# A change to a kernel

A Trainium2 kernel in Tile. Each change is traced through the code before it is run; then its result is given, and at the end why.

## The inputs

From the reference program:

~~~python
D_MODEL = 1024
BATCH = 1
SEQ = 512
DEPTH = 1
PLE_DIM = 256
D_FF = 2816
N_HEADS = 8
N_KV_HEADS = 2
HEAD_DIM = 64
HEADS_PER_GROUP = N_HEADS // N_KV_HEADS
NSA_WIDTH = N_HEADS * HEAD_DIM
KV_WIDTH = N_KV_HEADS * HEAD_DIM
S5_WIDTH = D_MODEL - NSA_WIDTH
S5_GROUP = 16
S5_GROUPS = S5_WIDTH // S5_GROUP
S5_STATE = 64
CMP_LEN = 32
CMP_STRIDE = 16
CMP_HIDDEN = 256
SEL_BLOCK = 64
SEL_TOPK = 16
WINDOW = 512
Q_BLOCK = 128
ROPE_THETA = 10000.0
RMS_EPS = 1e-6
NEG = -1e30
BIG = 1e9
IN_COLS = NSA_WIDTH + 6 * KV_WIDTH + 3 * N_HEADS + S5_WIDTH
kernel_name = "hybrid_nsa_s5_macaron_block"
~~~

The reference program's inputs, by name, type and shape:

~~~text
x: float32 [1, 512, 1024]
p: float32 [1, 1, 512, 256]
norm_ffn1: float32 [1, 1024]
ffn1_w1: float32 [1, 1024, 2816]
ffn1_w3: float32 [1, 1024, 2816]
ffn1_w2: float32 [1, 2816, 1024]
norm_mix: float32 [1, 1024]
w_in: float32 [1, 1024, 1816]
cmp_pe_k: float32 [1, 32, 64]
cmp_pe_v: float32 [1, 32, 64]
cmp_wk1: float32 [1, 2048, 256]
cmp_wk2: float32 [1, 256, 64]
cmp_wv1: float32 [1, 2048, 256]
cmp_wv2: float32 [1, 256, 64]
s5_a_re: float32 [1, 32, 64]
s5_a_im: float32 [1, 32, 64]
s5_log_dt: float32 [1, 32]
s5_b_re: float32 [1, 32, 64, 16]
s5_b_im: float32 [1, 32, 64, 16]
s5_c_re: float32 [1, 32, 16, 64]
s5_c_im: float32 [1, 32, 16, 64]
s5_d: float32 [1, 32, 16]
s5_w_glu: float32 [1, 512, 512]
s5_b_glu: float32 [1, 512]
w_out: float32 [1, 1024, 1024]
norm_ffn2: float32 [1, 1024]
ffn2_w1: float32 [1, 1024, 2816]
ffn2_w3: float32 [1, 1024, 2816]
ffn2_w2: float32 [1, 2816, 1024]
norm_ple: float32 [1, 1024]
w_ple_gate: float32 [1, 1024, 1024]
w_ple: float32 [1, 256, 1024]
norm_final: float32 [1024]
~~~

## The kernel

This version passes the check below. Parts that the changes do not touch are left out, as marked.

~~~python
import math
from contextlib import ExitStack, nullcontext
import numpy as np
import concourse.bass as bass
import concourse.tile as tile
from concourse import mybir
from concourse._compat import with_exitstack
F32 = mybir.dt.float32
FR = mybir.dt.float32r
BF = mybir.dt.bfloat16
I32 = mybir.dt.int32
AF = mybir.ActivationFunctionType
OP = mybir.AluOpType
AX = mybir.AxisListType
D_MODEL = 1024
SEQ = 512
PLE_DIM = 256
D_FF = 2816
KT = D_MODEL // 128
FT_N = D_FF // 128
CHUNKS = [range(0, 6), range(6, 12), range(12, 17), range(17, 22)]
UNIT = 1024
NEG = -1e30
MAGIC = 12582912.0
LOG2E = 1.4426950408889634
NG = 32
GC = 4
NCH = NG // GC
def _ffn_order():
    order = []
    for c, fl in enumerate(CHUNKS):
        order.append(("up", fl[0]))
        if c:
            order.append(("down", c - 1))
        order.extend(("up", f) for f in fl[1:])
    order.append(("down", len(CHUNKS) - 1))
    return order
FFN_ORDER = _ffn_order()
def _unit_widths():
    w = []
    def ffn():
        for kind, i in FFN_ORDER:
            w.extend([UNIT, UNIT] if kind == "up" else [UNIT] * len(CHUNKS[i]))
    ffn()
    w.extend([UNIT] * 12)
    w.extend([840, 840, 560])
    w.extend([UNIT] * 8)
    w.extend([UNIT] * 2)
    w.extend([UNIT] * 8)
    w.extend([UNIT] * 2)
    ffn()
    w.extend([UNIT] * 8)
    return w
UNIT_W = _unit_widths()
UNIT_OFF = np.concatenate([[0], np.cumsum(UNIT_W)]).tolist()
@with_exitstack
def block_kernel(ctx: ExitStack, tc: tile.TileContext, a: dict, out: bass.AP):
    nc = tc.nc
    V, S, G, PE = nc.vector, nc.scalar, nc.gpsimd, nc.tensor
    PS = bass.MemoryType.PSUM
    pers = ctx.enter_context(tc.tile_pool(name="pers", bufs=1, side="right"))
    ring = ctx.enter_context(tc.tile_pool(name="ring", bufs=1, side="right"))
    psum = ctx.enter_context(tc.tile_pool(name="psum", bufs=2, space=PS))
    dram = ctx.enter_context(tc.tile_pool(name="dram", bufs=1, space=bass.MemoryType.DRAM))
    def pad(pool, n):
        if n:
            pool.tile([128, n // 4], F32, name="pad", bufs=1)
    def bank(tag, shape=(128, 512), dt=F32):
        return psum.tile(list(shape), dt, tag=tag, name="ps_" + tag)
    h = pers.tile([128, KT, SEQ], F32, name="h")
    pad(pers, PADS[0])
    xv = a["xT"].rearrange("(k p) t -> p k t", p=128)
    gains = pers.tile([128, 4, KT], F32, name="gains")
    raws, loads = {}, {}
    def load_unit(i, q, parts=None):
        w = UNIT_W[i]
        raw = ring.tile([128, UNIT], F32, tag="raw", name="raw", bufs=4)
        src = a["wpack"][128 * UNIT_OFF[i]:128 * UNIT_OFF[i + 1]]
        raws[i] = raw
        if parts is None:
            loads[i] = q.dma_start(raw[:, :w], src.rearrange("(p c) -> p c", c=w))
            return None
        src = src.rearrange("(n p c) -> n p c", p=128, n=len(parts))
        return [lambda c=c, i=i: q.dma_start(raw[:, c], src[i]) for i, c in enumerate(parts)]
    PARTS = [slice(i * 256, i * 256 + 256) for i in range(UNIT // 256)]
    w0, w1 = (load_unit(i, nc.sync, PARTS) for i in range(2))
    nc.scalar.dma_start(gains, a["gains"])
    for k in range(KT):
        if k % 2 == 0:
            w0[k // 2]()
        nc.sync.dma_start(h[:, k, :], xv[:, k, :])
        if k % 2 == 0:
            w1[k // 2]()
    load_unit(2, nc.sync)
    load_unit(3, nc.sync)
    ident = pers.tile([128, 128], F32, name="ident")
    nc.sync.dma_start(ident, a["ident"])
    identb = pers.tile([128, 128], BF, name="identb")
    G.tensor_copy(identb, ident)
    onesr = pers.tile([128, 128], FR, name="ones")
    ones = onesr.bitcast(F32)
    G.memset(ones, 1.0)
    pinned = tc.keep_in_program_order
    def mm(o, lhsT, rhs, start, stop, **kw):
        return PE.matmul(o, lhsT, rhs, start=start, stop=stop, **kw)
    unit_i = [0]
    wz = ring.tile([128, UNIT], FR, tag="hi", name="wz", bufs=3)[:, :SEQ // 2].bitcast(BF)
    V.memset(wz, 0.0)
    cold = bank("D")
    for i in range(COLD):
        pinned(mm(cold, wz[:, :128], wz, True, True))
    def unit(raw_only=False, keep=None, q=nc.scalar, after=None, at=None):
        i = unit_i[0] if at is None else at
        if at is None:
            unit_i[0] += 1
        w = UNIT_W[i]
        if i not in raws:
            load_unit(i, q)
        raw = raws.pop(i)
        if raw_only:
            return raw
        return split(raw, (slice(0, w),), keep, after)
    def free(i):
        return i
    def split_parts(raw, parts, keep=None, after=None, kept=free):
        pool, n = (keep, 5) if keep else (ring, 3)
        hi = pool.tile([128, UNIT], FR, tag="hi", name="hi", bufs=n)
        lo = pool.tile([128, UNIT], FR, tag="lo", name="lo", bufs=n)
        for c in parts:
            p, q = S.copy(hi[:, c], raw[:, c]), None
            with tc.issue_after(after.ins) if after else nullcontext():
                q = V.tensor_tensor(lo[:, c], raw[:, c], hi[:, c].bitcast(F32), OP.subtract)
            kept(p), kept(q)
            yield hi, lo
    def split(raw, parts=(slice(0, UNIT),), keep=None, after=None, kept=free):
        return list(split_parts(raw, parts, keep, after, kept))[-1]
    def mm3(o, wh, wl, xh, xl, first, last, kept=free):
        kept(mm(o, wh, xh, first, False))
        kept(mm(o, wh, xl, False, False))
        kept(mm(o, wl, xh, False, last))
    xpool = ctx.enter_context(tc.tile_pool(name="xpool", bufs=1))
    npool = ctx.enter_context(tc.tile_pool(name="npool", bufs=1, side="right"))
    class Norm:
        def __init__(self, gi, pool):
            self.gi = gi
            self.xh = pool.tile([128, KT, SEQ], FR, tag="xh", name="xh")
            self.xl = pool.tile([128, KT, SEQ], FR, tag="xl", name="xl")
            self.acc = npool.tile([128, SEQ], F32, tag="acc", name="acc", bufs=1)
        def split_k(self, k):
            g = gains[:, self.gi, k:k + 1]
            p = self.scaled = S.activation(self.xh[:, k, :], h[:, k, :], AF.Copy, scale=g)
            self.last = V.scalar_tensor_tensor(self.xl[:, k, :], h[:, k, :], g, self.xh[:, k, :].bitcast(F32),
                                               OP.mult, OP.subtract)
            return p, self.last
        def square(self, k, adder, tmp=None):
            if k == 0:
                return S.activation(self.acc, h[:, k, :], AF.Square)
            else:
                sq = tmp(k) if tmp else npool.tile([128, SEQ], F32, tag="sq", name="sq", bufs=1)
                S.activation(sq, h[:, k, :], AF.Square)
                if k == 1 and self.gi in WIDE:
                    adder.scalar_tensor_tensor(self.acc, self.acc, D_MODEL / 128 * 1e-6, sq, OP.add, OP.add)
                else:
                    adder.tensor_tensor(self.acc, self.acc, sq, OP.add)
        def feed(self, k):
            self.split_k(k)
            self.square(k, V)
        def quarter(self, r, c):
            return [[x[:, 4 * r + k, 256 * c:256 * c + 256] for x in (self.xh, self.xl)] for k in range(4)]
        def finish(self, pin=False):
            ah, al, t = (npool.tile([128, SEQ], d, tag=g, name=n, bufs=1)
                         for g, n, d in (("dg", "ah", FR), ("sq", "al", FR), ("dg", "nw", F32)))
            y = self.rb = npool.tile([128, SEQ], F32, tag="rb", name="rb", bufs=1)
# ... lines 174 to 185 left out
    class Scaled(Norm):
        def __init__(self, gi, pool):
            self.gi = gi
            self.acc = npool.tile([128, SEQ], F32, tag="acc", name="acc", bufs=1)
        def feed(self, k):
            self.square(k, V)
        def spread(self, tmp, xpool, pool, pb):
            self.rb = pb
            self.xh, self.xl = (xpool.tile([128, KT, SEQ], FR, tag=n, name=n) for n in ("xh", "xl"))
            xs = [tmp() for _ in range(KT // 2)]
            def row(k):
                return xs[k // 2][:, k % 2]
            def scale(k):
                pinned(V.scalar_tensor_tensor(row(k), h[:, k, :], gains[:, self.gi, k:k + 1], pb, OP.mult, OP.mult))
                S.copy(self.xh[:, k], row(k))
# ... lines 201 to 206 left out
            def quarter(r, c, i):
                return xs[2 * r + i][:, :, 256 * c:256 * c + 256]
            def combine(n, a, b, op):
                t = tmp().rearrange("p a (b c) -> p (a b) c", c=256)
                with tc.issue_after(self.last.ins):
                    for i in range(2):
                        V.tensor_tensor(t[:, 2 * i:2 * i + 2], a(i), b(i), op)
                hi = pool.tile([128, 4, 256], FR, name=f"sh{n}")
                lo = pool.tile([128, 4, 256], FR, name=f"sl{n}")
                S.copy(hi, t)
                V.tensor_tensor(lo, t, hi.bitcast(F32), OP.subtract)
                return [(hi[:, k], lo[:, k]) for k in range(4)], lambda i: t[:, 2 * i:2 * i + 2]
# ... lines 219 to 224 left out
    def rsqrt_rows(parts, nb, pin=False, beside=None):
        steps = rsqrt_steps(parts, nb, pin, beside=beside)
        next(steps)
        return next(steps)
    def rsqrt_steps(parts, nb, pin=False, pin_last=False, beside=None):
# ... lines 230 to 235 left out
        ms, ri, t = (npool.tile([128, 4], F32, tag=n, name=n, bufs=2)[:, :nb] for n in ("ms", "ri", "nt"))
# ... lines 237 to 246 left out
        dg = npool.tile([128, 4, 128], FR if split_rows else F32, tag="dg", name="dg")[:, :nb]
        if split_rows:
            rh, rl = (npool.tile([128, 4], d, tag=n, name=n, bufs=1) for n, d in (("rh", FR), ("rl", F32)))
            dl = npool.tile([128, 4, 128], FR, tag="sq", name="dl", bufs=1)
# ... lines 251 to 270 left out
    def dump_h():
        for k in range(KT):
            nc.sync.dma_start(out.rearrange("(k p) t -> p k t", p=128)[:, k, :], h[:, k, :])
    negh = pers.tile([128, 4], F32, name="negh")
    G.memset(negh, -0.5)
    def ffn(nrm, done, pools, plain, bg=None, first=None):
        wait = next(bg) if bg else None
        fast = bg is None
        with ExitStack() as fctx:
            hp, fp, cp, xp = pools
            hid, ahead = {}, []
            def hidden(f, t3):
                hq = hp.tile([128, 2, SEQ], FR, tag="hq", name="hq")
                hh, hl = hq[:, 0], hq[:, 1]
                if fast or f >= plain:
                    S.copy(hh, t3)
                else:
                    V.tensor_copy(hh, t3)
                V.tensor_tensor(hl, t3, hh.bitcast(F32), OP.subtract)
                hid[f] = (hh, hl)
            def up_fast(f):
                r0 = unit(True).rearrange("p (b c) -> p b c", b=2)
                r1 = unit(True).rearrange("p (b c) -> p b c", b=2)
                u0 = split(r0.rearrange("p b c -> p (b c)"))
                s13 = cp.tile([128, 2, 512], F32, tag="s13", name="s13", bufs=1)
                V.tensor_tensor(s13, r0, r1[:, 0:1].to_broadcast([128, 2, 512]), OP.add)
                made = []
                u1 = split(s13.rearrange("p b c -> p (b c)"), kept=made.append)
                aa = xp.tile([128, 2, 512], FR, tag="aa", name="aa")
                ah, al = aa[:, 0], aa[:, 1]
                with tc.issue_after(made[0].ins):
                    S.copy(ah, r1[:, 1])
                V.tensor_tensor(al, r1[:, 1], ah.bitcast(F32), OP.subtract)
                s24 = cp.tile([128, 2, 512], F32, tag="s24", name="s24", bufs=1)
                V.tensor_tensor(s24[:, 0], s13[:, 1], r0[:, 0], OP.add)
                V.tensor_tensor(s24[:, 1], s24[:, 0], r1[:, 1], OP.add)
                made2 = []
                u2 = split(s24.rearrange("p b c -> p (b c)"), kept=made2.append)
                zx, zy, zz = bank("A"), bank("B"), bank("D")
                lo, hi = slice(0, 256), slice(256, 512)
                def product(o, w, half, x, first):
                    for k in range(4):
                        sl = slice(512 * half + k * 128, 512 * half + (k + 1) * 128)
                        for i, (a_, b_) in enumerate(((0, 0), (0, 1), (1, 0))):
                            mm(o, w[a_][:, sl], x[k][b_], first and k + i == 0, k == 3 and i == 2,
                               skip_group_check=True)
                def copied(n, o):
                    t = cp.tile([128, 256], F32, tag=n, name=n)
                    S.copy(t, o)
                    return t
                product(zx[:, lo], u0, 0, nrm.quarter(0, 0), True)
                p1 = copied("p1", zx[:, lo])
                product(zz[:, hi], u0, 1, nrm.t[3], True)
                p = {}
                def seventh():
                    product(zy[:, lo], u1, 0, nrm.t[2], True)
                    p[7] = copied("p7", zy[:, lo])
                def fifth():
                    product(zz[:, lo], u1, 1, nrm.t[0], False)
                    p[5] = copied("p5", zz[:, lo])
                for step in (fifth, seventh) if fast and f == plain else (seventh, fifth):
                    step()
                p7, p5 = p[7], p[5]
                product(zx[:, lo], (ah, al), 0, nrm.quarter(1, 0), False)
                product(zy[:, lo], u2, 0, nrm.t[1], False)
                product(zz[:, lo], u2, 1, nrm.quarter(1, 1), False)
                t1 = fp.tile([128, SEQ], F32, tag="t1", name="t1")
                t3 = fp.tile([128, SEQ], F32, tag="t3", name="t3")
                e = cp.tile([128, 256], F32, tag="e", name="e")
                with tc.issue_after(made2[0].ins):
                    S.activation(t1[:, lo], zx[:, lo], AF.Silu)
                V.tensor_tensor(e, zy[:, lo], p1, OP.subtract)
                V.tensor_tensor(t1[:, hi], p7, e, OP.subtract)
                V.tensor_tensor(t3[:, hi], e, p5, OP.subtract)
                V.tensor_tensor(t1[:, hi], t1[:, hi], zz[:, lo], OP.add)
                V.tensor_tensor(t3[:, lo], e, zz[:, hi], OP.add)
                S.activation(t1[:, hi], t1[:, hi], AF.Silu)
                V.tensor_tensor(t3, t1, t3, OP.mult)
                hidden(f, t3)
                paced(t3)
            def paced(t3):
                if bg and wait is not None:
                    state["step"] = pace.tile([128, 1], F32, tag="step", name="step", bufs=3)
                    V.tensor_copy(state["step"], t3[:, 0:1])
            def renorm(k):
                row = k, k + KT // 2
                xs = [fp.tile([128, SEQ], F32, tag=n, name="xr") for n in ("t1", "t3")]
                raw = ring.tile([128, 2, SEQ], F32, tag="raw", name="xraw", bufs=4)
                for i, k_ in enumerate(row):
                    nc.sync.dma_start(raw[:, i], xv[:, k_, :])
                for i, (k_, t) in enumerate(zip(row, xs)):
                    V.scalar_tensor_tensor(t, raw[:, i], gains[:, nrm.gi, k_:k_ + 1], nrm.rb, OP.mult, OP.mult)
                    S.copy(nrm.xh[:, k_, :], t)
                    V.tensor_tensor(nrm.xl[:, k_, :], t, nrm.xh[:, k_, :].bitcast(F32), OP.subtract)
                c = slice(0, 256), slice(256, 512)
                t = xp.tile([128, 4, 256], F32, tag="aa", name="xt")
                sums = [xp.tile([128, 4, 256], FR, name=f"{n}{k}") for n in ("sh", "sl")]
                for i in range(4):
                    nrm.t[i].append([x[:, i] for x in sums])
                V.tensor_tensor(t[:, 0], xs[0][:, c[0]], xs[0][:, c[1]], OP.subtract)
                V.tensor_tensor(t[:, 1], xs[1][:, c[1]], t[:, 0], OP.add)
# ... lines 372 to 375 left out
            def up_pair():
                w00, w01, w10 = (unit(after=a_) for a_ in (None, nrm.last, nrm.last))
                z = [[bank("A"), bank("B")] for _ in range(2)]
                def part(f, j, w, k, i):
                    sl = slice(k * 128, (k + 1) * 128)
                    x_ = (nrm.xh, nrm.xl, nrm.xh)[i]
                    pinned(mm(z[f][j], w[i // 2][:, sl], x_[:, k, :], k + i == 0, k == KT - 1 and i == 2))
                def row(fs, k):
                    for f, j, w, n in ((0, 0, w00, 3), (0, 1, w01, 2), (1, 0, w10, 2)):
                        for i in range(n if f in fs else 0):
                            part(f, j, w, k, i)
                for fs, k in [((0,), 0), ((0,), 1), ((1,), 0), ((1,), 1)] + [((0, 1), k) for k in range(2, KT)]:
                    row(fs, k)
                w11 = unit()
                for f, j, w in ((0, 1, w01), (1, 0, w10)):
                    for k in range(KT):
                        part(f, j, w, k, 2)
                gate(0, z[0])
                for k in range(KT):
                    for i in range(3):
                        part(1, 1, w11, k, i)
                gate(1, z[1])
            def gate(f, z):
                t1 = fp.tile([128, SEQ], F32, tag="t1", name="t1")
                t3 = fp.tile([128, SEQ], F32, tag="t3", name="t3")
                S.activation(t1, z[0], AF.Silu)
                V.tensor_tensor(t3, t1, z[1], OP.mult)
                hidden(f, t3)
                paced(t3)
            def up(f):
# ... lines 406 to 409 left out
                wu = first if f == 0 and first else [ahead.pop() if ahead else unit(), unit()]
                z = [bank("C"), bank("C")] if f == 2 else [bank("A"), bank("B")]
                both = [(j, k) for j in range(2) for k in range(KT)]
                if f == 0:
                    both = [(j, k) for k in range(KT) for j in range(2)]
                for j, k in both:
                    sl = slice(k * 128, (k + 1) * 128)
                    mm3(z[j], wu[j][0][:, sl], wu[j][1][:, sl], nrm.xh[:, k, :], nrm.xl[:, k, :],
                        k == 0, k == KT - 1, pinned if f == 0 and first else free)
                if f == 0:
                    ahead.append(split(unit(True), kept=pinned))
                    p = pinned(nrm.square(0, V))
                    with tc.issue_after(p.ins):
                        for k in range(1, KT):
                            nrm.square(k, V, lambda k: fp.tile([128, SEQ], F32, tag=("t1", "t3")[k % 2], name="sq"))
                if not hasattr(nrm, "rb"):
                    nrm.finish()
                    state["rb"] = nrm.copied.ins
                if f > RENORM:
                    return gate(f, z)
                t1 = fp.tile([128, SEQ], F32, tag="t1", name="t1")
                t3 = fp.tile([128, SEQ], F32, tag="t3", name="t3")
                V.tensor_tensor(t1, z[0], nrm.rb, OP.mult)
                S.activation(t1, t1, AF.Silu)
                V.tensor_tensor(t3, z[1], nrm.rb, OP.mult)
                V.tensor_tensor(t3, t1, t3, OP.mult)
                hidden(f, t3)
                paced(t3)
            def down(fl, last, between=None):
                n = len(fl)
                o = {}
                order = [(m, j) for m in range(KT) for j in range(n)]
                if last:
                    order = [(m, j) for m in range(2) for j in range(n - 1)] + [(m, n - 1) for m in range(2)]
                    order += [(m, j) for m in range(2, KT) for j in range(n)]
                us = {}
                for m, j in order:
                    if j == 0:
                        o[m] = bank("C")
                    i, q = divmod(m * n + j, 8)
                    if i not in us:
                        us[i] = unit()
                    sl = slice(q * 128, (q + 1) * 128)
                    mm3(o[m], us[i][0][:, sl], us[i][1][:, sl], *hid[fl[j]], j == 0, j == n - 1,
                        pinned if last and m < 2 else free)
                    if j < n - 1:
                        continue
                    V.scalar_tensor_tensor(h[:, m, :], o[m], 0.5, h[:, m, :], OP.mult, OP.add)
                    if last:
                        done(m)
                    if between and m % 2 == 0:
                        between(m // 2)
            for kind, i in FFN_ORDER:
                if kind == "up":
                    up(i)
                    for _ in range(4):
                        if wait is not None and i >= wait:
                            wait = next(bg, None)
                else:
                    if bg and i == 1:
                        xp, cp = xp(fctx)
                    down(CHUNKS[i], i == len(CHUNKS) - 1, renorm if bg and i == 1 else None)
    s5i = dram.tile([128, NG, 256], F32, tag="s5i", name="s5i")
    fd, cd, sd = (s5i[:, :, i:j] for i, j in ((0, 128), (128, 192), (192, 256)))
    s5o = dram.tile([128, NG, 256], F32, tag="s5o", name="s5o")
    md, gd = (s5o[:, :, i:j] for i, j in ((0, 128), (128, 256)))
    r8 = pers.tile([128, NG], F32, name="r8")
    def s5_constants(sp, late_pool):
        yield 3
        if True:
            def paced(by=None):
                seen = late_pool.tile([128, 1], F32, tag="seen", name="seen")
                return tc.issue_after(G.tensor_copy(seen, state["step"] if by is None else by).ins)
            def t32(name, n=1):
                return sp.tile([128, n, NG], F32, name=name) if n > 1 else sp.tile([128, NG], F32, name=name)
            def late(dst, src):
                with tc.issue_after(loads[7].ins):
                    nc.scalar.dma_start(dst, src)
            prm = t32("prm", 3)
            late(prm, a["s5_prm"])
            bx = sp.tile([128, 2, NG, 16], F32, tag="bx", name="bx")
            late(bx, a["s5_b"])
            cx = sp.tile([128, 2, NG, 16], F32, name="cx")
            late(cx, a["s5_c"])
            dk = sp.tile([16, NG], F32, name="dk")
            late(dk, a["s5_dT"])
            sgn = late_pool.tile([128, 2], F32, name="sgn")
# ... lines 497 to 499 left out
            def exp(dst, src, w):
                xc, kk, f, p = (sp.tile([128, w], F32, tag=f"ex{i}", name=f"ex{i}") for i in range(4))
                ii = sp.tile([128, w], I32, tag="exi", name="exi")
# ... lines 503 to 514 left out
            PI = (3.140625, 9.67502593994140625e-4, 1.50995798977e-7)
            def reduce_pi(x, k, ph, mult):
                V.tensor_scalar(k, ph, 1.0 / (mult * math.pi), MAGIC, OP.mult, OP.add)
                V.tensor_scalar(k, k, -MAGIC, None, OP.add)
                src = ph
                for c in PI:
                    V.scalar_tensor_tensor(x, k, -c * mult, src, OP.mult, OP.add)
                    src = x
# ... lines 523 to 533 left out
            J = 9
            ph, px, kk, z = t32("ph", J), t32("px", J), t32("pk", J), t32("pz", J)
            sn, cs = (late_pool.tile([128, J, NG], F32, name=n) for n in ("sn", "cs"))
# ... lines 537 to 594 left out
            dd = sp.tile([16, NG, 16], F32, name="dd")
            V.tensor_tensor(dd, ident[:16, None, :16].to_broadcast([16, NG, 16]),
                            dk[:, :, None].to_broadcast([16, NG, 16]), OP.mult)
            b2 = sp.tile([128, 2, NG, 16], F32, name="b2")
            bt = sp.tile([128, NG, 16], F32, tag="bt", name="bt")
            def bc(t):
                return t[:, :, None].to_broadcast([128, NG, 16])
# ... lines 602 to 610 left out
            zz = late_pool.tile([128, 1, 112], F32, tag="zz", name="zz")
# ... lines 612 to 616 left out
            ft = sp.tile([128, NG, 8, 16], F32, tag="big0", name="ft")
# ... lines 618 to 627 left out
            fs = late_pool.tile([128, NG, 128], F32, tag="big1", name="fs")
# ... lines 629 to 634 left out
            gt = sp.tile([128, NG, 9, 16], F32, tag="big0", name="gt")
            cp = sp.tile([128, NG, 16], F32, name="cp")
            ct = sp.tile([128, NG, 16], F32, tag="bt", name="ct")
# ... lines 638 to 650 left out
            kt = late_pool.tile([16, NG, 128], F32, tag="big1", name="kt")
# ... lines 652 to 666 left out
            tcs = late_pool.tile([128, 2, NG, 64], F32, tag="big1", name="tcs")
            tc_, ts_ = tcs[:, 0], tcs[:, 1]
            w1 = late_pool.tile([128, NG, 32], F32, tag="bx", name="w1")
# ... lines 670 to 673 left out
            for j in range(6):
# ... lines 675 to 680 left out
                dr, di = tc_[:, :, n:2 * n], ts_[:, :, n:2 * n]
                t = w1[:, :, 0:n]
                with paced():
                    G.tensor_tensor(t, si, bi, OP.mult)
# ... lines 685 to 693 left out
    pace = ctx.enter_context(tc.tile_pool(name="pace", bufs=1, side="right"))
    def feed_next(gi, pool=xpool, kind=Norm):
        def done(m):
            if m == 0:
                state["n"] = kind(gi, pool)
            state["n"].feed(m)
        return done
    n1 = Norm(0, xpool)
    steps = [split_parts(unit(True), PARTS, kept=pinned) for _ in range(2)]
    first = [None, None]
    for k in range(KT):
        if k % 2 == 0:
            first[0] = next(steps[0])
        for p in n1.split_k(k):
            pinned(p)
        if k % 2 == 0:
            first[1] = next(steps[1])
    with ExitStack() as f1:
        hp1 = f1.enter_context(tc.tile_pool(name="hid", bufs=7, reuse_waits="tile"))
        pad(pace, PADS[4])
        fp1 = f1.enter_context(tc.tile_pool(name="ffn", bufs=2, side="right", reuse_waits="tile"))
        s5d = f1.enter_context(tc.tile_pool(name="s5d", bufs=1, side="right", reuse_waits="tile"))
        s5c = ExitStack()
        sp = s5c.enter_context(tc.tile_pool(name="s5c", bufs=1, side="right", reuse_waits="tile"))
        def combos(fctx):
            s5c.close()
            n1.t = [], [], [], []
            pool = fctx.enter_context(tc.tile_pool(name="sums", bufs=1, reuse_waits="tile"))
            pad(pool, XSHIFT)
            beside = fctx.enter_context(tc.tile_pool(name="combos", bufs=1, reuse_waits="tile"))
            pad(beside, 512 - XSHIFT)
            return pool, beside
        bg = s5_constants(sp, s5d)
        ffn(n1, feed_next(1), (hp1, fp1, None, combos), PLAIN[0], bg, first)
        for _ in bg:
            pass
# ... lines 730 to 733 left out
    ud = dram.tile([4, 8, 128, 64], F32, tag="ud", name="ud")
    qd = dram.tile([2, 128, 2, SEQ], F32, tag="qd", name="qd")
    kd = dram.tile([128, 2, SEQ], F32, tag="kd", name="kd")
    kcd = dram.tile([64, 2, SEQ], F32, tag="kcd", name="kcd")
    vcd = dram.tile([2, 64, SEQ], F32, tag="vcd", name="vcd")
    def mixer(ctx):
        mp = ctx.enter_context(tc.tile_pool(name="mix", bufs=1, reuse_waits="tile"))
        KA = mp.tile([128, 4, SEQ], FR, name="KA")
        KB = mp.tile([128, 4, SEQ], FR, name="KB")
        VL = mp.tile([128, 4, 4, 128], FR, name="VL")
        VLc = mp.tile([128, 2, 128], FR, name="VLc")
        KAc = mp.tile([128, 192], FR, name="KAc")
        ind = mp.tile([128, 128], FR, name="ind")
        pad(mp, 128)
        gp1 = mp.tile([128, 4, 24], F32, name="gp1")
        maskq = mp.tile([128, 128], BF, name="maskq")
        maskk = mp.tile([128, 128], BF, name="maskk")
        cmq = mp.tile([128, 4, 32], BF, name="cmq")
        for dst, n in ((maskq, "maskq"), (maskk, "maskk"), (cmq, "cmaskq"), (ind[64:128], "ind")):
            G.dma_start(dst, a[n])
        sel = mp.tile([48, 8], F32, name="sel")
        nc.sync.dma_start(sel, a["sel"])
        orow = mp.tile([48, 3], F32, name="orow")
        nc.sync.dma_start(orow, a["orow"])
        pe = mp.tile([128, 2, 16], F32, name="pe")
        nc.sync.dma_start(pe, a["pe"])
        w2 = mp.tile([128, 2, 2, 64], F32, name="w2")
        nc.sync.dma_start(w2, a["cmp_w2"])
        bglu = mp.tile([128, 4], F32, name="bglu")
        nc.sync.dma_start(bglu, a["b_glu"])
        zero = mp.tile([128, 1], F32, name="zero")
        pad(mp, PADS[1])
        G.memset(zero, 0.0)
        tp = ctx.enter_context(tc.tile_pool(name="tmp", bufs=1, reuse_waits="tile"))
        s5x = ExitStack()
        s5w = s5x.enter_context(tc.tile_pool(name="s5w", bufs=2, reuse_waits="tile"))
        def fills():
            for br in range(2):
                V.tensor_copy(KB[64:112, 2 * br:2 * br + 2, :],
                              orow[:, br + 1:br + 2, None].to_broadcast([48, 2, SEQ]))
            V.tensor_scalar(bglu, bglu, 0.5, None, OP.mult)
            V.tensor_copy(VLc.rearrange("p g d -> p (g d)"), zero[:, 0:1].to_broadcast([128, 256]))
            V.tensor_copy(KAc, zero[:, 0:1].to_broadcast([128, 192]))
        at = {}
# ... lines 778 to 781 left out
        def proj(name, tag="A", beside=None):
            wu = unit(at=next(at[name]))
            o = bank(tag)
            for k in range(KT):
                sl = slice(k * 128, (k + 1) * 128)
                for j, (w_, x_) in enumerate(((0, nm.xh), (0, nm.xl), (1, nm.xh))):
                    p = mm(o, wu[w_][:, sl], x_[:, k, :], k + j == 0, k == KT - 1 and j == 2)
                    if beside is not None:
                        pinned(p)
                if beside and k in beside:
                    beside[k]()
            return o
        table = []
        def act(*args, **kw):
            with tc.issue_after(table[0].ins):
                S.activation(*args, **kw)
        def gelu2(o, x, w, tag):
            t = (npool if tag == "acc" else tp).tile([128, SEQ], F32, tag=tag, name="gt", bufs=1)[:, :w]
            act(t, x, AF.Square)
            V.scalar_tensor_tensor(t, t, 1 / 0.044715, x, OP.add, OP.mult)
            act(t, t, AF.Tanh, scale=math.sqrt(2 / math.pi) * 0.044715)
            V.scalar_tensor_tensor(o, t, 1.0, x, OP.add, OP.mult)
        def s5_input():
            norm = rsqrt_steps([nm.acc], 4, True, True)
            out = []
            def spread():
                nm.ri, pb = next(norm)
                nm.rb = npool.tile([128, SEQ], F32, tag="rb", name="rb", bufs=1)
                c = V.tensor_copy(nm.rb, pb)
                for t, raw in zip((cosr, sinr), ropes):
                    V.tensor_tensor(t, raw, nm.rb, OP.mult)
                with tc.issue_after(c.ins):
                    fills()
            sides = {SUMS_U: lambda: next(norm)}, {CAST_U: spread}, {}, None
            for m in range(4):
                out.append(proj("u", TU[m % 2], sides[m]))
                for i in (() if m == 0 else (0, 1) if m == 1 else (m,)):
                    ut = mp.tile([128, 8, 64], F32, tag="ut", name="ut", bufs=2)
# ... lines 820 to 824 left out
        turn = mp.tile([128, 2, SEQ], F32, tag="turn", name="turn")
        cosr, sinr = turn[:, 0], turn[:, 1]
        ropes = []
        for i in range(2):
            raw = tp.tile([128, SEQ], F32, tag=f"r{i + 1}", name="rope")
            nc.gpsimd.dma_start(raw, a["rope"][:, i])
            ropes.append(raw)
        u8 = s5w.tile([128, NG, 64], F32, tag="u8", name="u8", bufs=1)
        zs = [s5w.tile([128, 2, GC, 64], F32, name="z", bufs=1, tag=f"z{i}") for i in range(2)]
        for z in zs:
            G.memset(z[:, :, :, 0:1], 0.0)
        def s5_in(j):
            si_ = s5w.tile([128, GC, 256], F32, tag="si", name="si", bufs=3)
            G.dma_start(si_, s5i[:, GC * j:GC * j + GC])
            so = s5w.tile([128, 3, GC, 128], F32, tag="so", name="so")
# ... lines 840 to 847 left out
            t1, t2 = (s5w.tile([128, GC, 64], F32, tag=n, name=n, bufs=1) for n in ("t1", "t2"))
# ... lines 849 to 852 left out
            vv = s5w.tile([128, GC, 64], F32, tag="vv", name="vv", bufs=1)
# ... lines 854 to 860 left out
        def swapped(so, after):
            with tc.issue_after(after.ins):
                for r in (0, 64):
                    S.copy(so[1][64 - r:128 - r], so[0][r:r + 64, :, 128:256])
# ... lines 865 to 878 left out
        def s5_back(m, yc):
            p = bank(TP, (128, 64, 8))
            for t in range(8):
                PE.transpose(p[:, :, t], yc[:, t], ident[:64, :64])
            if m < 2:
                yt = mp.tile([128, SEQ], F32, tag="ut", name="yt", bufs=2)
            else:
                yt = npool.tile([128, SEQ], F32, tag=("sq", "dg")[m - 2], name="yt", bufs=1)
            S.copy(yt, p.rearrange("p c t -> p (c t)"))
            yts.append(yt)
        yts = []
        def s5_all():
# ... lines 891 to 893 left out
            for j in range(NCH):
                nxt = s5_in(j + 1) if j + 1 < NCH else None
                yield
                if j % 2 == 0:
                    ysb = s5w.tile([64, 8, 128], F32, tag="ysb", name="ysb", bufs=1)
# ... lines 899 to 905 left out
        def rotary(name, dst, tag):
# ... lines 907 to 909 left out
            a1, b1, a2, b2 = (tp.tile([128, SEQ], F32, tag=n, name=n) for n in ("r1", "rb1", "r2", "r3"))
# ... lines 911 to 919 left out
        def keys():
            yield from rotary("k", kd, "A")
            halves = slice(0, 64), slice(64, 128)
            kfs = [mp.tile([128, SEQ], F32, tag="ra", name="kf", bufs=2) for _ in range(2)]
# ... lines 924 to 933 left out
        def cmp_kv():
            o = proj("kc")
            ta = mp.tile([128, SEQ], F32, tag="ra", name="ra", bufs=2)
            tb = tp.tile([128, SEQ], F32, tag="rb1", name="rb1")
# ... lines 938 to 946 left out
            ta = mp.tile([128, SEQ], F32, tag="ra", name="ra", bufs=2)
# ... lines 948 to 971 left out
        def windows(src, i, dst):
            ev = []
            for g in range(2):
                st = tp.tile([128, SEQ], F32, tag=f"r{g + 1}", name="cst")
# ... lines 976 to 987 left out
        def cmp_all():
            kt = [tp.tile([128, SEQ], F32, tag=n, name="cs") for n in ("rb1", "r3")]
# ... lines 990 to 1008 left out
            KBc = state["KBc"] = mp.tile([128, 4, 2, 128], FR, tag="turn", name="KBc")
            G.dma_start(KBc.rearrange("p q g j -> p (q g j)"), a["kbc"])
            ht = tp.tile([128, SEQ], F32, tag="r3", name="ht")[:, :256]
# ... lines 1012 to 1015 left out
            hid = npool.tile([128, SEQ], F32, tag="acc", name="chid", bufs=1)[:, :256].rearrange("p (m c) -> p m c", m=2)
# ... lines 1017 to 1035 left out
        def glu():
# ... lines 1037 to 1041 left out
            for k in range(4):
                for p, n in ((yh, "eh"), (yl, "el")):
                    p.append(ap_.tile([128, 512], FR, tag=n, name="y" + n, bufs=4))
                S.copy(yh[k], yts[k])
                V.tensor_tensor(yl[k], yts[k], yh[k].bitcast(F32), OP.subtract)
            for m in range(4):
# ... lines 1048 to 1054 left out
                sg = mp.tile([128, SEQ], F32, tag="ra", name="sg", bufs=2)
# ... lines 1056 to 1080 left out
        nmax = mp.tile([128, 4, 3, 8], F32, name="nmax")
        den = mp.tile([128, 4, 3, 8], F32, name="den")
        def queries(qb):
            tq = slice(qb * 128, (qb + 1) * 128)
            def make():
                pool = mp if qb > 1 else ap_
                QA, QB = (pool.tile([128, 8, 128], FR, tag=n, name=n, bufs=2) for n in ("QA", "QB"))
                if qb > 1:
                    S.copy(QB[64:128], ind[64:128, None, :].bitcast(F32).to_broadcast([64, 8, 128]))
                else:
                    G.dma_start(QB[64:128].rearrange("p h q -> p (h q)"), a["ind8"])
                envs[qb].update(QA=QA, QB=QB)
                return QA, QB
            if qb == 3:
                QA, QB = make()
            qf = mp.tile([128, 4, 128], F32, tag="ra", name="qf", bufs=2)
            halves = slice(0, 64), slice(64, 128)
            def load(i):
                nc.sync.dma_start(qf[halves[i]], qd[i].rearrange("(h r) a t -> (r a) h t", h=4)[:, :, tq])
            load(0)
            if qb < 3:
                load(1)
                yield
                QA, QB = make()
# ... lines 1105 to 1113 left out
        def scores(qb, tags="B"):
            nk = (qb + 1) * 128
            QA, QB = envs[qb]["QA"], envs[qb]["QB"]
# ... lines 1117 to 1133 left out
        def compressed(*qbs):
            for qb in qbs:
                QA, QB = envs[qb]["QA"], envs[qb]["QB"]
# ... lines 1137 to 1142 left out
                ec = ap_.tile([128, 8, 32], F32, tag="ec", name="ec", bufs=1)
# ... lines 1144 to 1152 left out
        def shifts(q0, q1):
            n = 24 * (q1 - q0)
            cc = tp.tile([128, SEQ], FR, tag="rb1", name="cc")[:, :24 * 4].rearrange("p (q a c) -> p q a c", q=2, a=2)
            ccs.update({q0 + i: cc[:, i] for i in range(q1 - q0)})
            flat = "p q b h -> p (q b h)"
            t = tp.tile([128, SEQ], F32, tag="r3", name="lw")
# ... lines 1159 to 1179 left out
        def shift_rows(qb):
            ct = bank(CT, (48, 128))
            PE.transpose(ct, ccs[qb].rearrange("p a b -> p (a b)").bitcast(F32), ident)
            V.tensor_tensor(envs[qb]["QB"][64:112], ct[:, None, :].to_broadcast([48, 8, 128]),
                            sel[:, :, None].to_broadcast([48, 8, 128]), OP.mult)
        def values(qb, env):
            tq = slice(qb * 128, (qb + 1) * 128)
            QA, QB = env["QA"], env["QB"]
            for g in range(2):
# ... lines 1189 to 1193 left out
                for i, (br, kb) in enumerate(blocks):
# ... lines 1195 to 1208 left out
                    e = ap_.tile([128, 512], F32, tag="e", name="e", bufs=3)
                    eh = ap_.tile([128, 512], FR, tag="eh", name="eh", bufs=4)
# ... lines 1211 to 1215 left out
                    el = ap_.tile([128, 512], FR, tag="el", name="el", bufs=4)
# ... lines 1217 to 1223 left out
                t = ap_.tile([64, 2, 2, 128], F32, tag="pt", name="pt", bufs=1)
                S.copy(t.rearrange("p a b q -> p (a b q)"), po[64:128])
                o2 = ap_.tile([128, 2, 128], F32, tag="o2", name="o2")
# ... lines 1227 to 1232 left out
        oh = xpool.tile([128, KT, SEQ], FR, tag="xh", name="oh")
        ol = xpool.tile([128, KT, SEQ], FR, tag="xl", name="ol")
# ... lines 1235 to 1240 left out
        for step in PLAN.split():
            if step == "close":
                s5x.close()
                ap_ = ctx.enter_context(tc.tile_pool(name="att", bufs=2, reuse_waits="tile"))
# ... lines 1245 to 1258 left out
    x2pool = x2.enter_context(tc.tile_pool(name="xpool2", bufs=1, reuse_waits="tile"))
    pad(x2pool, XSHIFT)
    x2pad = x2.enter_context(tc.tile_pool(name="xpad2", bufs=1))
    pad(x2pad, 512 - XSHIFT)
    hp2 = x2.enter_context(tc.tile_pool(name="hid2", bufs=7, reuse_waits="tile"))
    fp2 = x2.enter_context(tc.tile_pool(name="ffn2", bufs=2, reuse_waits="tile"))
    pp = fp2.tile([128, 2, 512], F32, tag="s13", name="pp", bufs=1)
    nc.sync.dma_start(pp, a["pT"].rearrange("(k p) t -> p k t", p=128))
    ph = fp2.tile([128, 2, 512], FR, tag="s24", name="ph", bufs=1)
    pl = x2pool.tile([128, 2, 512], FR, tag="aa", name="pl")
# ... lines 1269 to 1272 left out
    for _ in out_half(range(4), feed_next(2, x2pool, Scaled), "AB"):
# ... lines 1274 to 1279 left out
    pled = dram.tile([D_MODEL, SEQ], F32, tag="pled", name="pled")
    norm2 = rsqrt_steps([n2.acc], 4, True, True)
    for m in range(KT):
# ... lines 1283 to 1285 left out
        for k in range(2):
# ... lines 1287 to 1292 left out
            if (m, k) == NORM_AT[1]:
                _, pb2 = next(norm2)
                n2.spread(lambda: hp2.tile([128, 2, SEQ], F32, tag="hq", name="xn"), xpool, x2pool, pb2)
        et = fp2.tile([128, SEQ], F32, tag=("t1", "t3")[m % 2], name="et")
# ... lines 1297 to 1301 left out
    with tc.tile_pool(name="gate", bufs=2, reuse_waits="tile") as gp:
        pad(gp, PADS[2])
        gf = gp.tile([128, KT], F32, tag="gf", name="gf", bufs=1)
        gp.tile([128, PADS[3] // 4], F32, name="gpad", bufs=1)
        ple = gp.tile([128, KT, SEQ], F32, tag="ple", name="ple", bufs=1)
# ... lines 1307 to 1309 left out
        acc = npool.tile([128, SEQ], F32, tag="acc", name="accf", bufs=1)
        hg = gp.tile([128, POOLED, SEQ], F32, tag="hg", name="hg", bufs=1)
        inv = gp.tile([128, SEQ // 2], F32, tag="inv", name="inv", bufs=1)
        wz = gp.tile([128, SEQ], BF, tag="wz", name="wz", bufs=1)
        G.memset(wz, 0.0)
        ov = out.rearrange("(k p) t -> p k t", p=128)
        def products(i, wu, cs, kept=free, beside={}):
            o = bank("AB"[i % 2])[:, :cs.stop - cs.start]
            for k in range(KT):
                sl = slice(k * 128, (k + 1) * 128)
                for j, (w_, x_) in enumerate(((0, ng.xh), (0, ng.xl), (1, ng.xh))):
                    kept(mm(o, wu[w_][:, sl], x_[:, k, cs], k + j == 0, k == KT - 1 and j == 2))
                if k in beside:
                    beside[k]()
            return o
        def gated(i, o, cs, kept=free, beside={}):
            n = cs.stop - cs.start
            t = gp.tile([128, SEQ], F32, tag="gt", name="gt")[:, :n]
# ... lines 1328 to 1336 left out
            sq = gp.tile([128, SEQ], F32, tag="gsq", name="gsq")[:, :n]
# ... lines 1338 to 1342 left out
            return sq
        def final(m, cs, pb, kept=free):
            kept(V.scalar_tensor_tensor(ple[:, m, cs], h[:, m, cs], gf[:, m:m + 1], pb, OP.mult, OP.mult))
        def gained(m, cs):
            S.activation(hg[:, m, cs], h[:, m, cs], AF.Copy, scale=gf[:, m:m + 1])
        def final_pool(m, cs, pb):
            G.tensor_tensor(ple[:, m, cs], hg[:, m, cs], pb, OP.mult)
        def store(m, cs, q):
            q.dma_start(ov[:, m:m + 2, cs], ple[:, m:m + 2, cs])
# ... lines 1352 to 1356 left out
        wl = {i: unit() for i in range(KT - 3, KT)}
        c0, c1 = slice(0, SEQ // 2), slice(SEQ // 2, SEQ)
        for i, wu in wl.items():
# ... lines 1360 to 1363 left out
        def ends(n):
            def emit():
                for m in [m for _, m in zip(range(n), rest)]:
                    final(m, c0, got[0], pinned)
            return emit
# ... lines 1369 to 1372 left out
        st = bank("D", (128, 4))[:, :2]
        def sums(t, first):
            for b in range(2):
                pinned(mm(st[:, b:b + 1], t[:, b * 128:(b + 1) * 128], ones[:, 0:1], first and not b,
                          not first and b == 1, skip_group_check=True))
        def warm(n):
            o = bank("C")
            for _ in range(n):
                pinned(mm(o, wz[:, :128], wz, True, True))
# ... lines 1382 to 1400 left out
POOLED = 2
COLD = 10
WARM = 9, 6
SUMS, CAST = 3, 2
SUMS_U, CAST_U = 7, 6
E = 2, 1, 3
PLAIN = 14, 2
RENORM = 12
WIDE = 0, 3
NORM_AT = (2, 0), (5, 1)
XSHIFT = 224
CT = "D"
VT = "CB", "CB", "C", "C"
TU, TQ, TW, TY, TP = "AD", "AA", "C", "D", "D"
TS = "AB", "AB", "BC", "BBBBBBBBBCBCBCBC"
GT = "acc", "acc", "acc", "r1"
PLAN = """u u u k s s u k k q s q s k Q p3 s s s k s Q s t3 t3 s t3 z t3 s s t3 s p3 s z c t3 t3 s s t3 t3 s g t3 c g t3 g t3
# ... lines 1418 to 1421 left out
DEBUG_STOP = None
PADS = 320, 0, 224, 24832, 60
def _pack_weights(x):
    f32 = np.float32
    units = []
    def add(arr):
        units.append(np.ascontiguousarray(arr, dtype=f32).reshape(-1))
    def up_tile(w, f):
        add(w[:, f * 128:(f + 1) * 128].reshape(KT, 128, 128).transpose(1, 0, 2))
    def m_major(w, ms, ks):
        tiles = [w[k * 128:(k + 1) * 128, m * 128:(m + 1) * 128] for m in ms for k in ks]
        for i in range(0, len(tiles), 8):
            add(np.concatenate(tiles[i:i + 8], axis=1))
    def half_tiles(w, v, f):
        for ws, hs in (((w, v), (0, 1)), ((v, w), (0, 1))):
            add(np.concatenate([t[512 * hf:512 * hf + 512, f * 128:(f + 1) * 128].reshape(4, 128, 128)
                                .transpose(1, 0, 2) for t, hf in zip(ws, hs)], axis=1))
    def ffn(w1, w3, w2, plain=FT_N):
        for kind, i in FFN_ORDER:
            if kind == "up" and i >= plain:
                half_tiles(w1, w3, i)
            elif kind == "up":
                up_tile(w1, i)
                up_tile(w3, i)
            else:
                m_major(w2, range(KT), CHUNKS[i])
# ... lines 1448 to 1480 left out
    for i in range(2):
        units[i] = units[i].reshape(128, UNIT // 256, 256).transpose(1, 0, 2).reshape(-1)
    return np.concatenate(units)
def _pairs(v, axis):
    return np.take(v, np.arange(64).reshape(2, 32).T.reshape(-1), axis=axis)
def _rope_tables():
    inv = np.float32(10000.0) ** (-np.arange(32, dtype=np.float32) / np.float32(32))
    ang = np.arange(SEQ, dtype=np.float32)[None, :] * inv.astype(np.float32)[:, None]
    t = np.stack([np.cos(ang.astype(np.float64)), np.sin(ang.astype(np.float64))], axis=1).astype(np.float32)
    return np.tile(t, (4, 1, 1))
def prep(x):
# ... lines 1492 to 1513 left out
    def dup(v):
        return np.concatenate([v, v], axis=0)
# ... lines 1516 to 1519 left out
    def pair(r, i):
        return c(np.stack([np.concatenate([r, i], axis=0), np.concatenate([i, r], axis=0)], axis=1))
# ... lines 1522 to 1527 left out
    return {
# ... lines 1529 to 1540 left out
        "ind8": c(np.tile(ind, (1, 8))),
# ... lines 1542 to 1553 left out
def kernel(**inputs):
    import concourse.bacc as bacc
    from concourse.bass_utils import run_bass_kernel_spmd
    arrays = prep(inputs)
    nc = bacc.Bacc("TRN2", target_bir_lowering=False, num_devices=1)
    aps = {n: nc.dram_tensor("in_" + n, v.shape, mybir.dt.from_np(v.dtype), kind="ExternalInput").ap()
           for n, v in arrays.items()}
    out = nc.dram_tensor("out_0", (D_MODEL, SEQ), F32, kind="ExternalOutput").ap()
    with tile.TileContext(nc, schedule_with_timeline_sim=True) as tc:
        block_kernel(tc, aps, out)
    r = run_bass_kernel_spmd(nc, [{"in_" + n: v for n, v in arrays.items()}], core_ids=[0])
    return np.ascontiguousarray(r.results[0]["out_0"].T)[None]
~~~

## The check

Each version is built for the chip and then run in the instruction-level simulator with its race detector on. The run must end, and the outputs must be finite and agree with the reference within bounds. A version can fail by a data race, a semaphore race, a deadlock, NaN or inf, wrong values, a read of memory that it has not written, or a refusal by the build. The simulator fills memory that was never written with NaN and refuses most reads of bytes that still belong to an earlier tile. Tile gives a tile its slot at its first write; tiles of one tag take their slots in the order in which the code first writes them, while other ready work may be reordered; a deadlock over slots is found when the kernel is built. The race detector takes semaphore waits and drains, with what follows from them, as order. Queue order serves between TensorE's matmuls and transposes, except in the row-tile case below; on another engine it does not order a compute instruction's write after an earlier compute instruction's read, whatever the distance. It also counts as data races, when nothing orders them, two engines on one PSUM bank and 32-partition quadrant, reads included; two matmuls from different row tiles of one tiling mode into one bank and quadrant; and two Pool instructions in which different Q7 cores both read or both write the same 16 partitions, the cores being counted from each operand's start partition. A wait on an engine's compute instruction covers its earlier compute instructions. Most reads of SBUF or PSUM bytes last written under another tensor's name are refused, padding included.

## Change 1, to the kernel above

~~~diff
--- before.py
+++ after.py
@@ -83,16 +83,14 @@
         src = src.rearrange("(n p c) -> n p c", p=128, n=len(parts))
         return [lambda c=c, i=i: q.dma_start(raw[:, c], src[i]) for i, c in enumerate(parts)]
     PARTS = [slice(i * 256, i * 256 + 256) for i in range(UNIT // 256)]
-    w0, w1 = (load_unit(i, nc.sync, PARTS) for i in range(2))
+    ws = [load_unit(i, nc.sync, PARTS) for i in range(4)]
     nc.scalar.dma_start(gains, a["gains"])
     for k in range(KT):
         if k % 2 == 0:
-            w0[k // 2]()
+            ws[0][k // 2]()
         nc.sync.dma_start(h[:, k, :], xv[:, k, :])
-        if k % 2 == 0:
-            w1[k // 2]()
-    load_unit(2, nc.sync)
-    load_unit(3, nc.sync)
+        for w in ws[2:] if k % 2 else ws[1:2]:
+            w[k // 2]()
     ident = pers.tile([128, 128], F32, name="ident")
     nc.sync.dma_start(ident, a["ident"])
     identb = pers.tile([128, 128], BF, name="identb")
@@ -407,17 +405,26 @@
                     return up_fast(f)
                 if fast:
                     return None if f else up_pair()
-                wu = first if f == 0 and first else [ahead.pop() if ahead else unit(), unit()]
-                z = [bank("C"), bank("C")] if f == 2 else [bank("A"), bank("B")]
-                both = [(j, k) for j in range(2) for k in range(KT)]
+                if f < 2:
+                    z = first[4 + f] if f else None
+                else:
+                    wu = [unit(), unit()]
+                    z = [bank("C"), bank("C")] if f == 2 else [bank("A"), bank("B")]
                 if f == 0:
-                    both = [(j, k) for k in range(KT) for j in range(2)]
-                for j, k in both:
+                    zs = [[bank("A"), bank("B")] for _ in range(2)]
+                    first.extend(zs)
+                    z = zs[0]
+                    for n, k in [(n, 2 * r + i) for r in range(KT // 2) for n in range(2) for i in range(2)]:
+                        sl = slice(k * 128, (k + 1) * 128)
+                        for j in range(2):
+                            wh, wl = first[2 * n + j]
+                            mm3(zs[n][j], wh[:, sl], wl[:, sl], nrm.xh[:, k, :], nrm.xl[:, k, :],
+                                k == 0, k == KT - 1, pinned)
+                for j, k in [(j, k) for j in range(2) for k in range(KT)] if f > 1 else ():
                     sl = slice(k * 128, (k + 1) * 128)
                     mm3(z[j], wu[j][0][:, sl], wu[j][1][:, sl], nrm.xh[:, k, :], nrm.xl[:, k, :],
-                        k == 0, k == KT - 1, pinned if f == 0 and first else free)
+                        k == 0, k == KT - 1)
                 if f == 0:
-                    ahead.append(split(unit(True), kept=pinned))
                     p = pinned(nrm.square(0, V))
                     with tc.issue_after(p.ins):
                         for k in range(1, KT):
@@ -440,7 +447,7 @@
                 o = {}
                 order = [(m, j) for m in range(KT) for j in range(n)]
                 if last:
-                    order = [(m, j) for m in range(2) for j in range(n - 1)] + [(m, n - 1) for m in range(2)]
+                    order = [(m, j) for m in range(2) for j in range(n - 1 - m)] + [(0, n - 1), (1, n - 2), (1, n - 1)]
                     order += [(m, j) for m in range(2, KT) for j in range(n)]
                 us = {}
                 for m, j in order:
@@ -699,15 +706,15 @@
             state["n"].feed(m)
         return done
     n1 = Norm(0, xpool)
-    steps = [split_parts(unit(True), PARTS, kept=pinned) for _ in range(2)]
-    first = [None, None]
+    steps = [split_parts(unit(True), PARTS, kept=pinned) for _ in range(4)]
+    first = [None] * 4
     for k in range(KT):
         if k % 2 == 0:
             first[0] = next(steps[0])
         for p in n1.split_k(k):
             pinned(p)
-        if k % 2 == 0:
-            first[1] = next(steps[1])
+        for i in (2, 3) if k % 2 else (1,):
+            first[i] = next(steps[i])
     with ExitStack() as f1:
         hp1 = f1.enter_context(tc.tile_pool(name="hid", bufs=7, reuse_waits="tile"))
         pad(pace, PADS[4])
@@ -1478,7 +1485,7 @@
     ffn(x["ffn2_w1"][0], x["ffn2_w3"][0], x["ffn2_w2"][0], PLAIN[1])
     m_major(x["w_ple_gate"][0], range(8), range(8))
     assert [len(t) // 128 for t in units] == UNIT_W
-    for i in range(2):
+    for i in range(4):
         units[i] = units[i].reshape(128, UNIT // 256, 256).transpose(1, 0, 2).reshape(-1)
     return np.concatenate(units)
 def _pairs(v, axis):
~~~

### Trace

1. The hunks, in order.
- Loads: units 0 to 3 are now all loaded in four 256-column parts into tag "raw" (bufs=4), interleaved with the `h` loads on nc.sync.
- `up`: f=0 runs the matmuls of f=0 and f=1 together into `zs`, two tiles each of PSUM tags A and B, reading `first[0..3]`. f=1 takes `z = first[4 + f]`. The `ahead` split is removed.
- `down`: a new order for m=0,1 in the last chunk (PSUM tag C, `us`).
- `steps` and `first` grow from 2 to 4 generators, each taking one "hi" and one "lo" tile of `ring`.
- `_pack_weights`: units 0 to 3 are repacked part-major.

2. Loads. Are all parts issued? On even k, `ws[0][k // 2]()` and `ws[1][k // 2]()` run. On odd k, `ws[2]` and `ws[3]` run with `k // 2`. k=0 gives part 0 of units 0 and 1, k=1 part 0 of units 2 and 3, k=6 part 3 of units 0 and 1, k=7 part 3 of units 2 and 3. All 16 parts are issued. Four raw tiles meet `bufs=4`, so the raw tag holds them.

With `parts`, `loads[i]` is not recorded for units 2 and 3. The only printed read is `loads[7]`, and unit 7 still goes through `load_unit(i, q)` with `parts=None`. The lambda's `i=i` default binds the part index, and `src` is per call, so each closure addresses its own unit.

3. Packing. The source view is `"(n p c) -> n p c", p=128, n=len(parts)`, that is [4, 128, 256]. The host side is `reshape(128, UNIT // 256, 256).transpose(1, 0, 2)`, now `for i in range(4)`. FFN_ORDER begins ("up",0), ("up",1), so units 0 to 3 are w1/w3 of f=0 and w1/w3 of f=1, each UNIT wide. Layout and view agree.

4. Index of `first` and unit count. `first = [None] * 4`, then `first.extend(zs)` puts zs[0] at index 4 and zs[1] at 5. For f=1, `first[5]` is zs[1], the pair for n=1. `first[2 * n + j]` is unit 2n+j, matching step 3. Units consumed through f=1: four in `steps`, none in `up(0)` or `up(1)`. Before the change it was 2+1+1=4. f=2 starts at unit 4 in both versions. Each `zs[n][j]` group sees k in rising order 0..7, with start at k==0 and stop at k==7, in its own bank: A and B have bufs=2 and hold two tiles each.

5. Slots of "hi" and "lo". `split_parts` has `pool, n = (keep, 5) if keep else (ring, 3)`, and the `steps` call passes no `keep`. So `hi = pool.tile([128, UNIT], FR, tag="hi", name="hi", bufs=n)` has 3 slots, as does "lo". `wz` also declares tag "hi" with `bufs=3`. Each generator allocates one hi and one lo and writes the four parts into them. The change does not touch these counts. Four units now need four hi tiles and four lo tiles. Are all four live at once?

6. First writes, by the loop over k.
- Earlier: `V.memset(wz, 0.0)` takes hi slot 1 of 3. It is released after the ten `cold` matmuls, which depend only on the memset.
- k=0: `next(steps[0])` writes hi0[:, 0:256] and lo0; `next(steps[1])` writes hi1 and lo1.
- k=1: `next(steps[2])` writes hi2 into wz's freed slot, and lo2 into the third lo slot. `next(steps[3])` writes hi3[:, 0:256] by `S.copy` and lo3 by `V.tensor_tensor`.

At that point hi0, hi1 and hi2 hold all three slots. hi3 needs one of them released, and a tile is released only after all its accessors.

7. Last readers of hi0, hi1, hi2. The matmul order is `(n, 2 * r + i) for r in range(4) for n in range(2) for i in range(2)`:
- r=0: (0,0), (0,1), (1,0), (1,1).
- r=1: (0,2), (0,3), (1,2), (1,3).
- r=3: (0,6), (0,7), (1,6), (1,7).

hi0 and hi1 are last read at (n=0, k=7), in r=3. hi2 is last read at (n=1, k=7, j=0). hi3 is first read at (n=1, k=0, j=1), in r=0. Every one of these matmuls is issued with `mm3(..., k == 0, k == KT - 1, pinned)`, and `pinned = tc.keep_in_program_order`. The matmul that reads hi3 in r=0 therefore stays ahead of the r=3 matmuls that release hi0 and hi1. The Trainium skill, "TensorE: Matmul & The Clock Gate", states that matmuls start and end in program order, and only weight loads are pulled ahead. None of the pinned matmuls behind it can pass the stalled matmul.

The cycle: the write of hi3 part 0 waits for the release of hi0, hi1 or hi2. Each release waits for an r=3 matmul. That matmul comes after the r=0 matmul on hi3, which waits for the write of hi3. The same holds for lo3 with three lo slots.

8. A second edge on ScalarE. `kept(p), kept(q)` pins the split copies, and the `split_k` instructions are pinned too. The copy into hi3 at k=1 precedes the copies of parts 1 to 3 of hi0 (k=2, 4, 6) and `xh[:, 2:8]`. hi0 cannot even be filled until hi3 has a slot, so the cycle closes here without the TensorE order. The passing version had the third unit split after the f=0 matmuls, with at most three tiles live and no fourth interleaved. The new code needs four at once on any pinned schedule.

9. `down`, last chunk, n=5. The order is (0,0..3), (1,0..2), (0,4), (1,3), (1,4). All ten pairs appear once, j rises within each m, `j == 0` starts and `j == n - 1` stops. Units by `divmod(m * n + j, 8)`: (0,0..3) give 0..3, (1,0..2) give 5..7, (0,4) gives 4, all i=0; (1,3) and (1,4) give 8 and 9, i=1. `us[0]` is made before `us[1]`, so the unit stream stays in order. Two C tiles fit bufs=2, and `done(0)` still precedes `done(1)`.

10. Removed block. `ahead.append(split(unit(True), kept=pinned))` goes, with its pinned copy and subtract. `pinned(nrm.square(0, V))` now follows the last pinned `steps` work. Its data dependencies on `h` remain Tile's. `nrm.rb` is made by `nrm.finish()` at f=0 before f=1 reads it; the body of `finish` is left out, as are the opening lines of `up` outside the diff. zs[1] stays live until `up(1)` reads it, and f=2 uses tag C, so no PSUM cycle shows in the printed lines.

11. Weighing. Loads, packing, indices, accumulation flags and the `down` order close cleanly. The one fault found is steps 5 to 8: four live tiles on tags "hi" and "lo" with three slots each, under pinned order on ScalarE, VectorE and TensorE. It holds on every schedule and arises before any simulation, since a deadlock over slots is found when the kernel is built. The forecast is a deadlock over the "hi"/"lo" slots at the first write of hi3.

Verdict before the run: it deadlocks (chance of passing: 3 in 100).

### Result

The version deadlocked.

~~~text
DeadlockException: Deadlock detected!
Tile raw_361 (needed by I-362, InstDMACopy from kernel.py::81) is waiting for a slot of tag 'raw' (without tag= or offset=, a tile's tag is its name) of pool 'ring' (bufs=4); all of that tag's slots are held by raw_69, raw_70, raw_71, raw_72.
Tile hi_150 (needed by I-152, InstTensorCopy from kernel.py::128) is waiting for a slot of tag 'hi' (without tag= or offset=, a tile's tag is its name) of pool 'ring' (bufs=3); all of that tag's slots are held by hi_134, hi_140, hi_146.
If the tiles on a line above must be live at the same time, raise bufs= for their tag or give some of them another tag.
  line 1569, in kernel: with tile.TileContext(nc, schedule_with_timeline_sim=True) as tc:
~~~

## Trying a fix

Steps 5 to 8 found it: `hi_150`, written at line 128, is hi3; `hi_134`, `hi_140` and `hi_146` are hi0 to hi2, filling `bufs=3`. `raw_361` waits behind it. Unit 3 needs storage elsewhere; the pool "hid" already has room before its hidden tiles.

~~~diff
--- before.py
+++ after.py
@@ -121,8 +121,7 @@
     def free(i):
         return i
-    def split_parts(raw, parts, keep=None, after=None, kept=free):
+    def split_parts(raw, parts, keep=None, after=None, kept=free, pair=None):
         pool, n = (keep, 5) if keep else (ring, 3)
-        hi = pool.tile([128, UNIT], FR, tag="hi", name="hi", bufs=n)
-        lo = pool.tile([128, UNIT], FR, tag="lo", name="lo", bufs=n)
+        hi, lo = pair or [pool.tile([128, UNIT], FR, tag=t, name=t, bufs=n) for t in ("hi", "lo")]
         for c in parts:
             p, q = S.copy(hi[:, c], raw[:, c]), None
@@ -707,5 +706,8 @@
         return done
     n1 = Norm(0, xpool)
-    steps = [split_parts(unit(True), PARTS, kept=pinned) for _ in range(4)]
+    f1 = ExitStack()
+    hp1 = f1.enter_context(tc.tile_pool(name="hid", bufs=7, reuse_waits="tile"))
+    spare = [hp1.tile([128, UNIT], FR, tag="hq", name=n) for n in ("hi", "lo")]
+    steps = [split_parts(unit(True), PARTS, kept=pinned, pair=p) for p in (None, None, None, spare)]
     first = [None] * 4
     for k in range(KT):
@@ -716,6 +718,5 @@
         for i in (2, 3) if k % 2 else (1,):
             first[i] = next(steps[i])
-    with ExitStack() as f1:
-        hp1 = f1.enter_context(tc.tile_pool(name="hid", bufs=7, reuse_waits="tile"))
+    with f1:
         pad(pace, PADS[4])
         fp1 = f1.enter_context(tc.tile_pool(name="ffn", bufs=2, side="right", reuse_waits="tile"))
~~~

Three units fill the ring's slots; unit 3 borrows two of seven "hq" slots of equal size, 4096 bytes per partition. The f=0 matmuls release them, while f=0 to f=4 have five others. No space is added. The main risk is hidden: if the left-out body of `finish` takes a PSUM tile of tag A or B, both are full until `nrm.rb` exists. Chance of passing: 77 in 100.

The patched version passed the check.

The run shows that storage for unit 3's pair outside the ring's three slots ends the deadlock; it was not run on a chip. The patch cures the fault and keeps the four-unit interleave, giving up no part of the change. Two "hq" slots stay busy until the f=0 loop's matmuls end. The risk named for `finish` was a guess at left-out lines; no such deadlock appeared. No hunk was tested alone.

## Why change 1 failed

The rule that decides the case is that tiles of one tag that must be live at the same time may not outnumber its `bufs`. It comes from the message; the count of four comes from the code. Before the change, two interleaved units plus one split placed after the f=0 matmuls protected these lines: that split could wait for a slot without holding back anything that had to release one.

On a chip. The build stops while the instructions are being ordered, so no program exists and nothing reaches a chip.

The trace in hindsight. Steps 5 to 7 decided it and hold: four hi tiles against three slots under pinned order, and the message names the fourth tile's copy. Step 8's ScalarE cycle follows from the code; which edge the builder met is not named. The shortage on "lo" does not appear in the message and was not run separately. The trace did not foresee the raw line, which is likely downstream. The patched version keeps the `zs` banks of step 4 and the `down` order of step 9, and passes with both. Step 10 rested on the left-out `finish`, as it said; the passing run shows no deadlock there.

To carry over. When a change raises the number of tiles in use together, for instance by filling more of them part by part in an interleaved loop, count the tiles of each tag that must be live at once against that tag's `bufs`. Check whether pinned order, or any other order that must be kept, puts the extra tile's first write ahead of the holders' last accesses.
